# A change to a kernel

A Trainium2 kernel in raw Bass. Each change is traced through the code before it is run; then its result is given, and at the end why.

## The inputs

From the reference program:

~~~python
D_MODEL = 1024
BATCH = 1
SEQ = 512
DEPTH = 1
N_MEM = 256
MIX_WIDTH = D_MODEL
DA_WIDTH = MIX_WIDTH // 2
CV_WIDTH = MIX_WIDTH - DA_WIDTH
DA_HEADS = 4
DA_VDIM = DA_WIDTH // DA_HEADS
DA_QKDIM = DA_VDIM // 2
ROT_DIM = DA_QKDIM // 4
ROPE_THETA = 500000.0
Q_BLOCK = 128
CV_KERNEL = 31
X_HEADS = 4
X_HEAD_DIM = D_MODEL // X_HEADS
D_FF = 2816
FFN_KERNEL = 3
EPS = 1e-6
Q_COLS = DA_HEADS * 2 * DA_QKDIM
K_COLS = DA_HEADS * 2 * DA_QKDIM
V_COLS = DA_HEADS * DA_VDIM
CV_COLS = 2 * CV_WIDTH
IN_COLS = Q_COLS + K_COLS + V_COLS + CV_COLS
SB_HEADS = 8
SB_HEAD_DIM = 128
SB_WIDTH = SB_HEADS * SB_HEAD_DIM
SB_BLOCK = 128
GDN_HEADS = 8
GDN_HEAD_DIM = 128
GDN_WIDTH = GDN_HEADS * GDN_HEAD_DIM
GDN_CONV = 4
GDN_CHUNK = 64
PEER_HEADS = 8
PEER_N_KEYS = 128
PEER_N_EXPERTS = PEER_N_KEYS * PEER_N_KEYS
PEER_D_KEY = 256
PEER_HALF = PEER_D_KEY // 2
PEER_TOPK = 16
PEER_TOKEN_BLOCK = 128
IN_WIDTH = 3 * SB_WIDTH + 3 * GDN_WIDTH + GDN_WIDTH + 2 * GDN_HEADS + 2 * D_MODEL
def setup_inputs(seed=0):
    out = dict(first_inputs(seed))
    for name, value in second_inputs(seed + 1).items():
        if name != "x":
            out[name + "_2"] = value
    return out
def setup_inputs(seed=0):
    import zlib
    import numpy as np
    out = dict(_drawn_inputs(seed))
    spreads = {}
    factors = {'subln_g': 3.09,
     'cv_ln_g': 3.518,
     'cv_ln_b': 3.933,
     'norm_cross_g': 8.0,
     'norm_mem_g': 7.666,
     'norm_ffn_g': 2.794,
     'mix_norm_w_2': 2.962,
     'sb_q_norm_w_2': 25.807,
     'sb_k_norm_w_2': 25.842,
     'gdn_out_norm_w_2': 15.914,
     'ffn_norm_w_2': 26.24}
    for name, (base, spread) in spreads.items():
        noise = np.random.default_rng([zlib.crc32(name.encode()), seed]).standard_normal(out[name].shape)
        drawn = base * np.exp(spread * noise) if base else spread * noise
        out[name] = __import__('jax').numpy.asarray(drawn.astype(out[name].dtype))
    for name, factor in factors.items():
        out[name] = (out[name] * factor).astype(out[name].dtype)
    return out
~~~

## The kernel

This version passes the check below. Parts that the changes do not touch are left out, as marked.

~~~python
import math
from contextlib import ExitStack
import numpy as np
import concourse.bass as bass
from concourse import mybir
P = 128
F32 = mybir.dt.float32
F32R = mybir.dt.float32r
U32 = mybir.dt.uint32
I32 = mybir.dt.int32
ALU = mybir.AluOpType
ACT = mybir.ActivationFunctionType
AX = mybir.AxisListType.X
D = 1024
S = 512
KB = D // P
TB = S // P
NMEM = 256
MB = NMEM // P
EPS = 1e-6
TAPS = 31
FFB = 2816 // P
NH2 = 8
GROUPS = 16
EARLY = 12
BESIDE = (1, 1, 1, 2, 2, 2, 2, 5)
LATE = GROUPS - EARLY
TG = S // 32
NEG = -1e30
CONSTS = {}
# ... lines 31 to 35 left out
N_CONST = _at
PARAMS = {}
# ... lines 38 to 44 left out
N_PARAM = _at
TILE = {}
# ... lines 47 to 52 left out
N_TILES = _at
# ... lines 54 to 56 left out
    def put(name, a):
        o, n = CONSTS[name]
        c[:, o:o + n] = a
# ... lines 60 to 86 left out
    def __init__(self, eng, sem):
        self.eng, self.sem, self.n = eng, sem, 0
    def __call__(self, ins):
        ins.then_inc(self.sem, 1)
        self.n = self.n + 1
        self.eng.wait_ge(self.sem, self.n)
class Side:
    def __init__(self, eng, sems, barrier_name, others):
        self.eng, self.sems = eng, sems
        self.n = {}
        self.phase, self.me, self.others = 0, barrier_name, others
    def wait(self, name, k=1):
        self.n[name] = self.n.get(name, 0) + k
        self.eng.wait_ge(self.sems(name), self.n[name])
    def at(self, name, value):
        if value > 0:
            self.eng.wait_ge(self.sems(name), value)
    def made(self, name):
        k = self.n.get("made " + name, 0)
        self.n["made " + name] = k + 1
        return k
    def prime(self, name, k=1):
        self.eng.drain().then_inc(self.sems(name), k)
    def arrive(self):
        self.phase += 1
        self.eng.drain().then_inc(self.sems(self.me), 1)
    def meet(self):
        self.arrive()
        for o in self.others:
            self.eng.wait_ge(self.sems(o), self.phase)
def build(nc, a, first=True, second=True):
    with ExitStack() as ctx:
        sem_of = {}
        def sems(name):
            if name not in sem_of:
                sem_of[name] = ctx.enter_context(nc.semaphore(name))
            return sem_of[name]
        def sb(name, shape, dt=F32, on=None):
            return (on or ctx).enter_context(nc.sbuf_tensor("sb_" + name, shape, dt))
        ps = [ctx.enter_context(nc.psum_tensor(f"bank{i}", [P, 512], F32)) for i in range(8)]
# ... lines 127 to 138 left out
        def C(name, i=0, n=None):
            o, w = CONSTS[name]
            return cst[:, o + i:o + i + (n or w)]
        def PM(name, i=0, n=1):
            return par[:, PARAMS[name][0] + i:PARAMS[name][0] + i + n]
# ... lines 144 to 146 left out
        def over(spec, inner=()):
            with ExitStack() as e:
                got = {n: sb(n, s, d, on=e) for n, s, d in spec}
                for more in inner:
                    got.update(more())
            return got
        B = {}
# ... lines 154 to 162 left out
        B.update(over([("merged", [P, 8, S], F32)], (
# ... lines 164 to 167 left out
            lambda: over([("gq", [P, 8, S], F32)], (
# ... lines 169 to 172 left out
                lambda: over([("goH", [P, 8, S], F32R), ("goL", [P, 8, S], F32R), ("gg", [P, 8, S], F32)]))))))
        B.update(over([("slots", [P, 3, S], F32)], (
            lambda: over([("qp", [P, 16, S], F32), ("keys", [P, 16, P], F32), ("work", [P, 256], F32),
                          ("cand", [P, 256], F32), ("v12", [P, 2, 16], F32), ("i12", [P, 8, 2, 16], U32),
                          ("cv", [P, 8, 16], F32), ("ci", [P, 8, 16], U32), ("cc", [P, 2, 8, 16], U32),
                          ("cf", [P, 2, 8, 16], F32), ("if12", [P, 8, 2, 16], F32), ("eq", [P, 2048], F32),
                          ("eg", [P, 4, P], F32)]),
            lambda: over([("onehot", [P, 4, 4, P], F32), ("gated", [P, 4, 4, P], F32),
                          ("stage", [P, 2, P, 32], F32)]))))
# ... lines 182 to 186 left out
        W = a["weights"]
        Wl = W[0:n_loop].rearrange("(j s) p f -> j s p f", s=4)
        ident, ones = C("ident"), C("ones")
        def freed(t):
            past = min(max(t - TILE["down"], 0), 22)
            return t // 2 - past // 2
        def tile_ready(E, t, j=None, per=0):
            E.eng.wait_ge(sems(f"tile_done{t % 2}"), t // 2 + 1 if j is None else t // 2 + 1 + per * j)
        def emptied(E, t, j=None, per=0):
            v = freed(t) + 1
            E.eng.wait_ge(sems(f"bank_free{t % 2}"), v if j is None else v + per * j)
        def empties(ins, t):
            ins.then_inc(sems(f"bank_free{t % 2}"), 1)
        def bank(t, w=S):
            return ps[t % 2][:, 0:w]
        def square(E, x, w=S):
            i = E.made("sq")
            E.at("sq_used", i - 3)
            nc.scalar.activation(sq[:, i % 4, 0:w], x, ACT.Square).then_inc(sems("sq_ready"), 1)
        def norm_act(E, groups, nk, src, nt=TB, split=False, squared=False, when=None, **_):
            w = nt * P
            for g in range(0 if squared else groups):
                for k in range(nk):
                    if when:
                        when(k)
                    square(E, src(g, k), w)
            root_act(E, groups * nt)
            if split:
                for g in range(groups):
                    for k in range(nk):
                        hi_part(E, split(g, k)[0], w)
        def root_act(E, m):
            E.wait("var_ready")
            nc.scalar.activation(st[:, 1, 0:m], st[:, 0, 0:m], ACT.Sqrt).then_inc(sems("std_ready"), 1)
        def sum_block(E, first, g=0, nt=TB):
            if first:
                E.at("var_ready", E.made("norm"))
            E.wait("sq_ready")
            i = E.made("sq")
            for t in range(nt):
                o = g * nt + t
                mm = nc.tensor.matmul(ps[2][:, o:o + 1], sq[:, i % 4, t * P:(t + 1) * P], ones[:, 0:1],
                                      start=(first and t == 0), stop=True, skip_group_check=True)
            mm.then_inc(sems("sq_used"), 1)
        def norm_pe(E, groups, nk, src, nt=TB, summed=False, **_):
            w = nt * P
            for g in range(0 if summed else groups):
                for k in range(nk):
                    sum_block(E, g == 0 and k == 0, g, nt)
            for g in range(groups):
                spread_pe(E, w)
        def spread_pe(E, w=S):
            i = E.made("rb")
            E.wait("diag_ready")
            E.at("rb_used", i - 1)
            nc.tensor.matmul(ps[3 + i % 2][:, 0:w], ones, dg[:, i % 2, 0:w],
                             start=True, stop=True).then_inc(sems("rb_ready"), 1)
        def norm_dve(E, chain, groups, nk, src, gain, scale, nt=TB, split=None, dst=None, each="lo_ready"):
            w = nt * P
            root_dve(E, chain, groups, nk, scale, nt)
            diagonal(E, 0, nt)
            held = []
            for g in range(groups):
                if g + 1 < groups:
                    diagonal(E, g + 1, nt)
                spread_out(E, g, nk, src, gain, w, split, dst, each, held)
        def root_dve(E, chain, groups, nk, scale, nt=TB):
            m = groups * nt
            v = nc.vector
            E.wait("sq_used", groups * nk)
            v.tensor_scalar(st[:, 0, 0:m], ps[2][:, 0:m], scale, EPS, ALU.mult, ALU.add).then_inc(sems("var_ready"), 1)
            E.wait("std_ready")
            chain(v.reciprocal(st[:, 2, 0:m], st[:, 1, 0:m]))
            chain(v.tensor_tensor(st[:, 3, 0:m], st[:, 2, 0:m], st[:, 2, 0:m], ALU.mult))
            chain(v.tensor_tensor(st[:, 3, 0:m], st[:, 3, 0:m], st[:, 0, 0:m], ALU.mult))
            chain(v.tensor_scalar(st[:, 3, 0:m], st[:, 3, 0:m], -0.5, 1.5, ALU.mult, ALU.add))
            chain(v.tensor_tensor(st[:, 4, 0:m], st[:, 2, 0:m], st[:, 3, 0:m], ALU.mult))
        def diagonal(E, g, nt=TB):
            i = E.made("diag")
            E.at("rb_ready", i - 1)
            nc.vector.tensor_tensor(dg[:, i % 2, 0:nt * P].rearrange("p (a b) -> p a b", b=P),
                                    ident.unsqueeze(1).to_broadcast([P, nt, P]),
                                    st[:, 4, g * nt:(g + 1) * nt].unsqueeze(2).to_broadcast([P, nt, P]),
                                    ALU.mult).then_inc(sems("diag_ready"), 1)
# ... lines 271 to 295 left out
        def norm_beside_pe(E, b, k):
            for n in (2 * (b % 4), 2 * (b % 4) + 1) if k == 6 else ():
                if b < 4:
                    sum_block(E, n == 0, n)
                else:
                    spread_pe(E)
        def norm_beside_act(E, b, src):
            for g in (2 * b, 2 * b + 1) if b < 4 else ():
                square(E, src(g, 0))
        def norm_beside_dve(E, chain, b, groups, nk, src, gain, scale, dst):
            if b == 4:
                root_dve(E, chain, groups, nk, scale)
                diagonal(E, 0)
            for g in (2 * b - 8, 2 * b - 7) if b >= 4 else ():
                if g + 1 < groups:
                    diagonal(E, g + 1)
                spread_out(E, g, nk, src, gain, S, None, dst, None, None)
        def hi_part(E, H, w=S):
            E.wait("v_ready")
            i = E.made("v")
            nc.scalar.activation(H, tmp[:, i % 4, 0:w], ACT.Copy).then_inc(sems("hi_ready"), 1)
        def lo_part(E, what, w=S, name="lo_ready"):
            i, (H, L) = what
            E.wait("hi_ready")
            nc.vector.tensor_tensor(L, tmp[:, i % 4, 0:w], H.bitcast(F32), ALU.subtract).then_inc(sems(name), 1)
        HS = lambda g, k: (hH[:, k, :], hL[:, k, :])
        X = lambda g, k: xT[:, k, :]
        def main_norm(name):
            return dict(groups=1, nk=KB, src=X, gain=lambda g, k: PM(name, k), scale=1.0 / D, split=HS, each="h_ready")
        def beside(name, gain, scale):
            at = lambda g, k: B[name][:, g, :]
            return dict(groups=8, nk=1, src=at, dst=at, gain=gain, scale=scale)
        NORMS = {
# ... lines 329 to 351 left out
        G = [{}, {}]
# ... lines 353 to 357 left out
        LEVELS = 7
        X_BANK, Y_BANK = (6, 4), (7, 5)
        col = lambda x: slice(x * P, (x + 1) * P)
        def second_pe(E, products, products_and_sums, parts_ready, one_tile, turn, h_hi, h_lo):
# ... lines 362 to 365 left out
            def tiles_beside_norm(name, at=0, after=None):
                for b in range(8):
                    one_tile(TILE[name] + at + b, h_hi, h_lo, ready=lambda k: norm_beside_pe(E, b, k))
                    if after and b:
                        after(b - 1)
                if after:
                    after(7)
            def turn_values(b):
                emptied(E, TILE["sb_qkv"] + 16 + b)
                E.at("sbv_turned", b - 1)
                for t in range(TB):
                    mm = turn(ps[5 + b % 2][:, t * P:(t + 1) * P], B["sbv"][:, b, t * P:(t + 1) * P])
                mm.then_inc(sems("sbv_turn"), 1)
            tiles_beside_norm("sb_qkv", 8)
# ... lines 380 to 383 left out
            def sb_scores(h, kb):
                E.at("sb_L", TB * h - kb)
                E.at("sb_ls", TB * h - kb)
                nc.tensor.matmul(ps[4 + kb][:, 0:qw[kb]], B["sbk"][:, h, kb * P:(kb + 1) * P],
                                 B["sbq"][:, h, kb * P:S], start=True, stop=True).then_inc(sems("sb_z"), 1)
            def sb_sums(h, kb):
                E.at("sb_L", TB * h + TB - kb)
                E.at("sb_la", TB * h - kb)
                if kb == TB - 1:
                    E.at("sb_o_copied", h - 1)
                mm = nc.tensor.matmul(ps[kb][:, 0:qw[kb]], C("low"), B["Lp"][:, offs[kb]:offs[kb] + qw[kb]],
                                      start=True, stop=True)
                for later in range(kb + 1, TB):
                    mm = nc.tensor.matmul(ps[kb][:, P * (later - kb):qw[kb]], ones,
                                          B["Lp"][:, offs[later]:offs[later] + qw[later]],
                                          start=False, stop=True, skip_group_check=True)
                mm.then_inc(sems("sb_S"), 1)
# ... lines 401 to 424 left out
            for t in range(TB):
                mm = turn(ps[5][:, t * P:(t + 1) * P], tmp[:, 0, t * P:(t + 1) * P])
            mm.then_inc(sems("ba_turned"), 1)
            products("gdn_qkv", 8, h_hi, h_lo)
# ... lines 429 to 433 left out
            E.meet()
            for tb in range(TB):
                ts = slice(tb * P, (tb + 1) * P)
                E.at("gd_end", 2 * tb)
                for c in range(2):
                    g = G[c]
                    E.at("gd_setup", 2 * tb + c)
                    for x in range(4):
                        turn(ps[0][:, col(x)], B["gk"][:, 4 * c + x, ts])
                    for x in range(4):
                        mm = turn(ps[1][:, col(x)], B["gv"][:, 4 * c + x, ts])
                    mm.then_inc(sems("gd_turned"), 1)
                    for y in range(2):
# ... lines 447 to 452 left out
                    mm.then_inc(sems("gd_kk"), 1)
                for lv in range(LEVELS):
                    for c in range(2):
                        g = G[c]
                        E.wait("gd_N")
                        if lv == 0 and c == 1:
                            E.at("gd_setup", 2 * tb + 2)
                        if lv:
                            E.wait("gd_T")
                            E.at("gd_R", 14 * tb + 2 * (lv - 1) + c + 1)
                        for x in range(4):
                            mm = pe.matmul(ps[X_BANK[c]][:, col(x)], g["N"][:, x], g["T"][:, x] if lv else ident,
                                           start=True, stop=True)
                        mm.then_inc(sems("gd_X"), 1)
                    for c in range(2 if lv else 0):
                        g = G[c]
                        E.wait("gd_Xc")
                        if lv < LEVELS - 1:
                            for x in range(4):
                                mm = pe.matmul(ps[Y_BANK[c]][:, col(x)], g["R"][:, x], g["X"][:, x], start=True, stop=True)
                            mm.then_inc(sems("gd_Y"), 1)
                        for x in range(4):
                            mm = pe.matmul(ps[X_BANK[c]][:, col(x)], g["X"][:, x], g["R"][:, x], start=True, stop=True)
                        mm.then_inc(sems("gd_YT"), 1)
                for c in range(2):
                    for x in range(4):
                        mm = pe.matmul(ps[c][:, col(x)], B["gk"][:, 4 * c + x, ts], B["state"][:, 4 * c + x], start=True, stop=True)
                    mm.then_inc(sems("gd_kS"), 1)
                for c in range(2):
                    g = G[c]
                    E.wait("gd_rhs")
                    for x in range(4):
                        mm = pe.matmul(ps[2 + c][:, col(x)], g["R"][:, x], g["N"][:, x], start=True, stop=True)
                    mm.then_inc(sems("gd_v"), 1)
                for c in range(2):
                    g = G[c]
                    E.wait("gd_vc")
                    for x in range(4):
                        pe.matmul(ps[4 + c][:, col(x)], B["state"][:, 4 * c + x], g["er"][:, x], start=True, stop=False)
                        mm = pe.matmul(ps[4 + c][:, col(x)], g["X"][:, x], g["aT"][:, x], start=False, stop=True)
                    mm.then_inc(sems("gd_o"), 1)
                    for x in range(4):
                        mm = pe.matmul(ps[6 + c][:, col(x)], g["kw"][:, x], g["X"][:, x], start=True, stop=True)
                    mm.then_inc(sems("gd_S"), 1)
            E.arrive()
            tiles_beside_norm("z")
            products("gate_gdn", 8, h_hi, h_lo)
            E.at("gz_done", 8)
            products("branch_gdn", 8, lambda k: B["goH"][:, k, :], lambda k: B["goL"][:, k, :])
            E.arrive()
            products_and_sums("out2", ready=lambda k: E.wait("merged_parts"))
            norm_pe(E, summed=True, **NORMS["ffn2"])
            E.arrive()
            products("wq", 16, h_hi, h_lo, ready=parts_ready)
            E.meet()
            t0 = TILE["peer"]
            pe.wait_ge(sems("keys_in"), 16)
            def key_scores(u):
                tb, h = u // 8, u % 8
                E.at("tk_read", 2 * (u - 1))
                for c in range(2):
                    mm = pe.matmul(ps[2 + u % 2][:, c * P:(c + 1) * P], B["qp"][:, 2 * h + c, tb * P:(tb + 1) * P],
                                   B["keys"][:, 2 * h + c, :], start=True, stop=True)
                mm.then_inc(sems("tk_scores"), 1)
            def turn_slots(tb):
                for c in range(3):
                    E.wait("tk_expert")
                    E.at("slots_copied", 3 * tb + c)
                    turn(ps[4][:, 0:P], B["eg"][:, c]).then_inc(sems("slots_turned"), 1)
            n = 0
            key_scores(0)
            for u in range(32):
                if u + 1 < 32:
                    key_scores(u + 1)
                for _ in range(BESIDE[u % 8]):
                    one_tile(t0 + n, h_hi, h_lo)
                    n += 1
                if u % 8 == 0 and u:
                    turn_slots(u // 8 - 1)
            turn_slots(3)
            E.meet()
            E.prime("gb_product")
            with pe.Fori(0, TG) as j:
                for r in range(8):
                    pe.wait_ge(sems("gb_rows"), 8 * j + (r + 1))
                    pe.wait_ge(sems("gb_copied"), 8 * j + max(r - 2, 1))
                    for x in range(4):
                        mm = pe.matmul(ps[2 + r % 4][:, x * P:(x + 1) * P], B["gated"][:, r % 4, x], B["onehot"][:, r % 4, x],
                                       start=True, stop=True)
                    mm.then_inc(sems("gb_product"), 1)
                    if r % 4 == 3:
                        one_tile(t0 + n + r // 4, h_hi, h_lo, S, j, 2)
            E.arrive()
            def v_tile(t, z, before, j, step, per_turn):
                def weighed(k):
                    if before is not None:
                        m = before + k + 2
                        pe.wait_ge(sems("pz_ready"), m + per_turn * j)
                one_tile(t, lambda k: B["pzH"][:, z, k, :], lambda k: B["pzL"][:, z, k, :], S, j, step, ready=weighed)
            t0 += 8 * EARLY
            with pe.Fori(0, LATE) as j:
                for e in range(8):
                    one_tile(t0 + e, h_hi, h_lo, S, j, 16)
                for d in range(8):
                    v_tile(t0 + 8 + d, 0, 0 if d == 0 else None, j, 16, 8)
            t0 += 16 * LATE
            with pe.Fori(0, EARLY // 2) as j:
                for i in range(2):
                    for d in range(8):
                        v_tile(t0 + 8 * i + d, 1 - i, 8 * (LATE + i) if d == 0 else None, j, 16, 16)
            E.meet()
        def second_act(E, eng, copy_tiles, squares_behind):
            if not first:
                eng.wait_ge(sems("x_in"), 16)
            def normed(k):
                if first and k < KB - 1:
                    E.wait("x_normed")
                elif first:
                    E.at("rb_used", 1 + 1 + 4 + 1 + 1 + 1 + 1)
            norm_act(E, when=normed, **NORMS["mix2"])
            E.meet()
            copy_tiles("sb_qkv", 8, lambda b: B["sbq"][:, b, :])
            for at, name, norm in ((8, "sbk", "sb_q"), (16, "sbv", "sb_k")):
                emptied(E, TILE["sb_qkv"] + at - 2)
                emptied(E, TILE["sb_qkv"] + at - 1)
                for b in range(8):
                    norm_beside_act(E, b, NORMS[norm]["src"])
                    copy_tiles("sb_qkv", 1, lambda _: B[name][:, b, :], at=at + b)
                    if b == 3:
                        root_act(E, 8 * TB)
            E.meet()
            for h in range(NH2 + 2):
                if h < NH2:
                    t_all = sb_t[h % 2]
# ... lines 587 to 594 left out
                if h >= 2:
                    E.wait("sb_o")
                    act.activation(B["sbq"][:, h - 2, :], ps[3][:, :], ACT.Copy).then_inc(sems("sb_o_copied"), 1)
                if 1 <= h <= NH2:
                    for kb in reversed(range(TB)):
# ... lines 600 to 604 left out
            for h in range(NH2):
                act.activation(B["oH"][:, h, :], B["sbq"][:, h, :], ACT.Copy).then_inc(sems("hi_ready"), 1)
            E.meet()
            copy_tiles("gate_sb", 8, lambda b: B["merged"][:, b, :], func=ACT.Sigmoid)
# ... lines 609 to 619 left out
            for i in range(25):
# ... lines 621 to 625 left out
                if 8 <= i < 24:
                    if i % 8 < 4:
                        E.at("g_silu", i // 8 * 8 - 8 + 2 * (i % 8) + 2)
                    norm_beside_act(E, i % 8, NORMS["l2_q" if i < 16 else "l2_k"]["src"])
                if i < 24:
                    t = TILE["gdn_qkv"] + i
                    tile_ready(E, t)
                    E.at("gconv", i - 3)
                    empties(act.activation(B["gpad"][:, i % 4, 3:S + 3], bank(t), ACT.Copy), t)
                if 8 <= i < 24 and i % 8 == 3:
                    root_act(E, 8 * TB)
                if 1 <= i <= 24:
                    E.at("gconv", i)
                    to = B[("gq", "gk", "gv")[(i - 1) // 8]][:, (i - 1) % 8, :]
                    act.activation(to, to, ACT.Silu).then_inc(sems("g_silu"), 1)
            E.meet()
            bank4 = lambda m: ps[m][:, :].rearrange("p (x t) -> p x t", x=4)
            for tb in range(TB):
                for c in range(2):
                    g = G[c]
                    E.at("gd_rows", 2 * (2 * tb + c) + 1)
                    E.at("gd_end", 2 * tb)
                    act.activation(g["er"], bank4(4), ACT.Exp).then_inc(sems("gd_er"), 1)
                    E.wait("gd_dT")
                    act.activation(g["X"], g["X"], ACT.Exp).then_inc(sems("gd_dTe"), 1)
                for lv in range(1, LEVELS):
                    for c in range(2):
                        E.at("gd_X", 14 * tb + 2 * lv + c + 1)
                        act.activation(G[c]["X"], bank4(X_BANK[c]), ACT.Copy).then_inc(sems("gd_Xc"), 1)
                for c in range(2):
                    E.wait("gd_v")
                    act.activation(G[c]["X"], bank4(2 + c), ACT.Copy).then_inc(sems("gd_vc"), 1)
            E.meet()
            for b in range(9):
                if b < 8:
                    norm_beside_act(E, b, NORMS["gdn"]["src"])
                    copy_tiles("z", 1, lambda _: B["gg"][:, b, :], at=b, func=ACT.Silu)
                if b == 3:
                    root_act(E, 8 * TB)
                for g in (2 * b - 10, 2 * b - 9) if b >= 5 else ():
                    E.at("gz", g + 1)
                    act.activation(B["goH"][:, g, :], B["gq"][:, g, :], ACT.Copy).then_inc(sems("hi_ready"), 1)
            copy_tiles("gate_gdn", 8, lambda b: B["gg"][:, b, :], func=ACT.Sigmoid)
            for b in range(8):
                E.wait("merged")
                act.activation(hH[:, b, :], B["merged"][:, b, :], ACT.Copy).then_inc(sems("hi_ready"), 1)
            E.meet()
            squares_behind("out2")
            norm_act(E, squared=True, **NORMS["ffn2"])
            eng.dma_start(B["keys"][:], a["keys"].rearrange("n d k -> d n k")).then_inc(sems("keys_in"), 16)
            E.meet()
            copy_tiles("wq", 16, lambda b: B["qp"][:, b, :])
            E.meet()
            t0 = TILE["peer"]
            def early_gelu(n, slot, used, at, j=None, per=0):
                t = t0 + n
                tile_ready(E, t, j, per)
                if j is not None or used:
                    eng.wait_ge(sems(f"spilled{slot}"), 16 * used if j is None else 16 * used + 16 * j)
                act.activation(sq[:, slot, :], bank(t), ACT.Gelu).then_inc(sems(f"bank_free{t % 2}"), 1)
                emptied(E, t, j, per)
                eng.dma_start(at, sq[:, slot, :]).then_inc(sems(f"spilled{slot}"), 16)
            def keep_slots(tb):
                for c in range(3):
                    E.wait("slots_turned")
                    act.activation(B["slots"][:, c, tb * P:(tb + 1) * P], ps[4][:, 0:P], ACT.Copy).then_inc(sems("slots_copied"), 1)
            n = 0
            for u in range(32):
                for _ in range(BESIDE[u % 8]):
                    early_gelu(n, n % 4, n // 4, acts[n])
                    n += 1
                if u % 8 == 0 and u:
                    keep_slots(u // 8 - 1)
                if u % 8 == 7:
                    E.wait("tk_centred")
                    act.activation(B["cv"][:], B["cv"][:], ACT.Exp).then_inc(sems("tk_exp"), 1)
            keep_slots(3)
            E.meet()
            E.prime("gb_copied")
            for jj in range(2):
                E.prime(f"stage_out{jj}", 16)
            acts4 = acts.rearrange("(a b) p t -> a b p t", b=4)
            with eng.Fori(0, TG // 2) as j:
                for jj in range(2):
                    for r in range(8):
                        eng.wait_ge(sems("gb_product"), 16 * j + (8 * jj + r + 2))
                        if r == 0:
                            eng.wait_ge(sems(f"stage_out{jj}"), 16 * j + 16)
                        ins = act.activation(B["stage"][:, jj, :, 4 * r:4 * r + 4].rearrange("p e t -> p t e"),
                                             ps[2 + r % 4][:, :].rearrange("p (t e) -> p t e", t=4), ACT.Copy)
                        ins.then_inc(sems("gb_copied"), 1)
                        if r % 4 == 3:
                            b = 2 * jj + r // 4
                            early_gelu(n + b, b, n // 4, acts4[bass.ds(j + n // 4, 1), b].rearrange("o p t -> p (o t)"), j, 2)
                    eng.wait_ge(sems("gb_copied"), 16 * j + (8 * jj + 9))
                    eng.dma_start(gates.rearrange("(j s) p e t -> j s p (e t)", s=2)[bass.ds(j, 1), jj].rearrange("o p f -> p (o f)"),
                                  B["stage"][:, jj].rearrange("p e t -> p (e t)")).then_inc(sems(f"stage_out{jj}"), 16)
            for jj in range(2):
                eng.wait_ge(sems(f"stage_out{jj}"), 16 * (TG // 2) + 16)
            for b in range(4):
                eng.wait_ge(sems(f"spilled{b}"), 16 * 2 * EARLY)
            E.meet()
            t0 += 8 * EARLY
            by_group = gates.rearrange("g p (n e) t -> n p g (e t)", e=8)
            with eng.Fori(0, LATE) as j:
                eng.wait_ge(sems("pz_v"), 8 * j + 1)
                eng.dma_start(B["Gt"][:], by_group[bass.ds(j + EARLY, 1)].rearrange("o p g f -> p (o g) f")).then_inc(
                    sems("gates_in"), 16)
                for e in range(8):
                    t = t0 + e
                    tile_ready(E, t, j, 8)
                    n = 8 * j + e
                    if e >= 2:
                        eng.wait_ge(sems("pz_v"), n)
                    act.activation(sq[:, e % 2, :], bank(t), ACT.Gelu).then_inc(sems(f"bank_free{t % 2}"), 1)
                    if e >= 1:
                        eng.wait_ge(sems("pz_v"), n + 1)
                        act.activation(B["pzH"][:, 0, e - 1, :], tmp[:, (e - 1) % 4, :], ACT.Copy).then_inc(sems("pz_hi"), 1)
                eng.wait_ge(sems("pz_v"), 8 * j + 9)
                act.activation(B["pzH"][:, 0, 7, :], tmp[:, 3, :], ACT.Copy).then_inc(sems("pz_hi"), 1)
            gh = gates.rearrange("g p (n f e) t -> n f p g (e t)", f=2, e=4)
            ah = acts.rearrange("(n f e) p t -> n f p e t", f=2, e=4)
            def load_half(i, f, j=None):
                m = 8 * (LATE + i - 1) + 4 * f + 4 + 1
                eng.wait_ge(sems("pz_v"), m if j is None else m + 16 * j)
                gsrc = gh[i, f] if j is None else gh[bass.ds(2 * j + i, 1), f].rearrange("o p g x -> p (o g) x")
                asrc = ah[i, f] if j is None else ah[bass.ds(2 * j + i, 1), f].rearrange("o p e t -> p (o e) t")
                eng.dma_start(B["Gt"][:, :, 4 * f:4 * f + 4, :].rearrange("p g e t -> p g (e t)"), gsrc).then_inc(sems(f"half_in{f}"), 16)
                eng.dma_start(B["Ga"][:, 4 * f:4 * f + 4, :], asrc).then_inc(sems(f"half_in{f}"), 16)
            def early_hi(i, j=None, load=None):
                for e in range(8):
                    m = 8 * (LATE + i) + e + 2
                    eng.wait_ge(sems("pz_v"), m if j is None else m + 16 * j)
                    act.activation(B["pzH"][:, (i + 1) % 2, e, :], tmp[:, e % 4, :], ACT.Copy).then_inc(sems("pz_hi"), 1)
                    if load is not None and e % 4 == 3:
                        load_half(load, e // 4, j)
# ... lines 762 to 769 left out
        def second_dve(E, eng, chain, add_tiles):
# ... lines 771 to 856 left out
            wide = lambda ap: ap.unsqueeze(1).to_broadcast(bc)
            for tb in range(TB):
                ts = slice(tb * P, (tb + 1) * P)
                gs = lambda m, c: B["ga"][:, m, tb, 4 * c:4 * c + 4].unsqueeze(2).to_broadcast(bc)
                def next_level(c, lv):
                    g = G[c]
                    v.tensor_tensor(g["N"], g["LT"], wide(C("levels", lv * P, P)), ALU.mult).then_inc(sems("gd_N"), 1)
                for c in range(2):
                    g = G[c]
                    h = slice(4 * c, 4 * c + 4)
                    E.at("gd_rows", 2 * (2 * tb + c))
                    v.tensor_tensor(d4(0), wide(C("upi")), gs(1, c), ALU.mult).then_inc(sems("gd_diag"), 1)
                    v.tensor_tensor(d4(1), wide(ident), gs(0, c), ALU.mult).then_inc(sems("gd_diag"), 1)
# ... lines 870 to 881 left out
                    chain(v.tensor_tensor(g["aT"], g["aT"], wide(C("upi")), ALU.mult))
                    E.at("gd_rows", 2 * (2 * tb + c) + 2)
                    v.tensor_tensor(g["LT"], g["LT"], bank4(5), ALU.mult).then_inc(sems("gd_setup"), 1)
                    E.wait("gd_setup")
                    next_level(c, 0)
                for lv in range(LEVELS):
                    for c in range(2):
                        g = G[c]
                        E.at("gd_X", 14 * tb + 2 * lv + c + 1)
                        if lv == 0:
                            v.tensor_tensor(g["T"], wide(ident), bank4(X_BANK[c]), ALU.subtract).then_inc(sems("gd_T"), 1)
                            v.tensor_tensor(g["R"], wide(ident), g["N"], ALU.subtract).then_inc(sems("gd_R"), 1)
                            E.at("gd_R", 14 * tb + c + 1)
                        if lv < LEVELS - 1:
                            next_level(c, lv + 1)
# ... lines 897 to 917 left out
            def gated_lo(g):
                E.wait("hi_ready")
                v.tensor_tensor(B["goL"][:, g, :], B["gq"][:, g, :], B["goH"][:, g, :].bitcast(F32), ALU.subtract).then_inc(sems("gz_done"), 1)
# ... lines 921 to 931 left out
            def merged_lo(b):
                E.wait("hi_ready")
                v.tensor_tensor(hL[:, b, :], B["merged"][:, b, :], hH[:, b, :].bitcast(F32), ALU.subtract).then_inc(sems("merged_parts"), 1)
# ... lines 935 to 950 left out
            for u in range(32):
                tb, h = u // 8, u % 8
                E.wait("tk_scores")
                for c in range(2):
# ... lines 955 to 978 left out
                eq = B["eq"][:].rearrange("p (n i) -> p n i", i=16)
                E.at("slots_turned", 3 * tb)
                for c in range(2):
                    E.at("tk_expert", 3 * tb + c)
                    chain(v.tensor_tensor(eq, B["cf"][:, c].rearrange("p h s -> p (h s)").unsqueeze(2).to_broadcast([P, P, 16]),
                                          C("iota", 0, 16).unsqueeze(1).to_broadcast([P, P, 16]), ALU.is_equal))
                    e4 = B["eq"][:].rearrange("p (h s i) -> p h s i", h=8, i=16)
                    chain(v.tensor_tensor(e4, e4, B["if12"][:, :, c].unsqueeze(2).to_broadcast([P, 8, 16, 16]), ALU.mult))
                    v.tensor_reduce(B["eg"][:, c], eq, AX, ALU.add).then_inc(sems("tk_expert"), 1)
                cvs = B["cv"][:]
                chain(v.tensor_copy(B["eg"][:, 3, 0:8], B["cv"][:, :, 0]))
                v.tensor_tensor(cvs, cvs, B["eg"][:, 3, 0:8].unsqueeze(2).to_broadcast([P, 8, 16]), ALU.subtract).then_inc(sems("tk_centred"), 1)
                E.wait("tk_exp")
                chain(v.tensor_reduce(B["eg"][:, 3, 8:16], cvs, AX, ALU.add))
                chain(v.reciprocal(B["eg"][:, 3, 16:24], B["eg"][:, 3, 8:16]))
                v.tensor_tensor(B["eg"][:, 2].rearrange("p (h s) -> p h s", h=8), cvs,
                                         B["eg"][:, 3, 16:24].unsqueeze(2).to_broadcast([P, 8, 16]), ALU.mult).then_inc(sems("tk_expert"), 1)
            E.meet()
            with eng.Fori(0, TG) as j:
                e1 = B["slots"][:, 0].rearrange("p (j r x) -> p j r x", j=TG, x=4)
                for r in range(8):
                    eng.wait_ge(sems("gb_product"), 8 * j + max(r - 2, 1))
                    v.tensor_tensor(B["onehot"][:, r % 4], C("iota").unsqueeze(1).to_broadcast(bc),
                                    e1[:, bass.ds(j, 1), r].rearrange("p o x -> p (o x)").unsqueeze(2).to_broadcast(bc), ALU.is_equal)
                    for x in range(4):
                        at = lambda c: B["slots"][:, c].rearrange("p (j n) -> p j n", j=TG)[:, bass.ds(j, 1), 4 * r + x]
                        ins = v.tensor_scalar(B["gated"][:, r % 4, x], C("iota"), at(1), at(2), ALU.is_equal, ALU.mult)
                    ins.then_inc(sems("gb_rows"), 1)
# ... lines 1007 to 1059 left out
        ENGINES = ("pe", "act", "dve")
        def side(eng, me):
            return Side(eng, sems, f"{me}_idle", [f"{o}_idle" for o in ENGINES if o != me])
# ... lines 1063 to 1083 left out
            def split_tile(s, t, landed, used, done):
                pool.wait_ge(sems(f"raw_in{s}"), landed)
                if t is None or t >= 2:
                    pool.wait_ge(sems(f"tile_done{s % 2}"), used)
                nc.gpsimd.tensor_tensor(cell[:, 0:1], cell[:, 1:2], cell[:, 1:2], ALU.add)
                nc.gpsimd.tensor_scalar(wH[:, s % 2, :], raw[:, s, :], 1.0, 0.0, ALU.mult, ALU.add).then_inc(
                    sems("weights_hi"), 1)
                pool.wait_ge(sems("weights_hi"), done)
                nc.gpsimd.tensor_tensor(wL[:, s % 2, :], raw[:, s, :], wH[:, s % 2, :].bitcast(F32),
                                        ALU.subtract).then_inc(sems("weights_split"), 1)
# ... lines 1094 to 1101 left out
        def _(pe):
            E = side(pe, "pe")
            def three(out, w, H, L, k, w_slot, start, stop):
                c = slice(P * k, P * k + P)
                pe.matmul(out, wH[:, w_slot, c], H, start=start, stop=False)
                pe.matmul(out, wH[:, w_slot, c], L, start=False, stop=False)
                return pe.matmul(out, wL[:, w_slot, c], H, start=False, stop=stop)
            def one_tile(t, H, L, w=S, j=None, step=0, ready=None):
                def plus(n, per):
                    return n if j is None else n + per * j
                pe.wait_ge(sems("weights_split"), plus(t + 1, step))
                if t >= 2 or j is not None:
                    pe.wait_ge(sems(f"bank_free{t % 2}"), plus(freed(t), step // 2))
                for k in range(8):
                    if ready:
                        ready(k)
                    mm = three(bank(t, w), w, H(k), L(k), k, t % 2, k == 0, k == 7)
                mm.then_inc(sems(f"tile_done{t % 2}"), 1)
            def parts_ready(k):
                if k < KB - 1:
                    E.wait("h_ready")
                else:
                    E.at("rb_used", E.n["made rb"])
# ... lines 1125 to 1137 left out
            def products_and_sums(name, ready=None):
                for b in range(KB + 2):
                    if b < KB:
                        one_tile(TILE[name] + b, h_hi, h_lo, ready=None if b else ready)
                    if b >= 2:
                        sum_block(E, b == 2)
            def turn(out, in_):
                return nc.tensor.transpose(out, in_, ident)
            h_hi = lambda k: hH[:, k, :]
            h_lo = lambda k: hL[:, k, :]
            pe.wait_ge(sems("consts_in"), 32)
            if first:
# ... lines 1150 to 1152 left out
                for b in range(8):
# ... lines 1154 to 1158 left out
                    for m in range(MB):
                        mm = turn(ps[5 + b % 2][:, m * P:(m + 1) * P], B["vmT"][:, b % 4, m * P:(m + 1) * P])
                    mm.then_inc(sems("mem_turn"), 1)
                norm_pe(E, summed=True, **NORMS["mix"])
# ... lines 1163 to 1165 left out
                def exchange(b):
                    emptied(E, TILE["in_qkv"] + b)
                    E.at("roped", b - 1)
                    nc.tensor.matmul(ps[3 + b % 2][:, :], C("swap"), B["qkT"][:, b, :], start=True,
                                     stop=True).then_inc(sems("swapped"), 1)
# ... lines 1171 to 1173 left out
                for b in range(4):
                    emptied(E, TILE["in_qkv"] + 8 + b)
                    E.at("v_copied", b - 1)
                    for t in range(TB):
                        mm = turn(ps[5 + b % 2][:, t * P:(t + 1) * P], B["vT"][:, b, t * P:(t + 1) * P])
                    mm.then_inc(sems("v_turned"), 1)
                E.meet()
                units = [(h, i) for h in range(4) for i in range(TB)]
                def scores(u):
                    h, i = units[u]
                    E.at("probs", 2 * (u - 2))
                    for c in range(2):
                        r = slice(64 * c, 64 * c + 64)
                        nc.tensor.matmul(ps[2 * (u % 3) + c][:, 0:P * (i + 1)],
                                                  B["qkT"][r, h, i * P:(i + 1) * P],
                                                  B["qkT"][r, 4 + h, 0:P * (i + 1)], start=True, stop=True).then_inc(sems("scores"), 1)
                scores(0)
                scores(1)
                for u in range(len(units) + 1):
                    if u + 2 < len(units):
                        scores(u + 2)
                    if u < len(units):
                        E.wait("att")
                        E.at("attT", u)
                        for kb in range(units[u][1] + 1):
                            mm = turn(ps[6][:, kb * P:(kb + 1) * P], B["att"][:, u % 2, kb * P:(kb + 1) * P])
                        mm.then_inc(sems("att_turned"), 1)
                    if u >= 1:
# ... lines 1202 to 1217 left out
                def mixed(k):
                    if k < 4:
                        E.at("rb_used", spread - 3 + k)
                    else:
                        E.wait("conv_parts")
# ... lines 1223 to 1226 left out
                for u in range(17):
# ... lines 1228 to 1237 left out
                    if u >= 1:
# ... lines 1239 to 1242 left out
                        for m in range(MB):
                            mm = turn(ps[4 + w % 2][:, m * P:(m + 1) * P], B["px"][:, w % 2, m * P:(m + 1) * P])
                        mm.then_inc(sems("att_turned"), 1)
                        if i == TB - 1:
# ... lines 1247 to 1277 left out
            if second:
                second_pe(E, products, products_and_sums, parts_ready, one_tile, turn, h_hi, h_lo)
            else:
                E.meet()
        @block.scalar
        def _(eng):
            E = side(eng, "act")
            eng.wait_ge(sems("consts_in"), 32)
            def copy_tiles(name, n, to, w=S, at=0, func=ACT.Copy):
                for b in range(n):
                    t = TILE[name] + at + b
                    tile_ready(E, t)
                    empties(act.activation(to(b), bank(t, w), func), t)
            def squares_behind(name):
                for b in range(KB):
                    emptied(E, TILE[name] + b)
                    square(E, xT[:, b, :])
            if first:
# ... lines 1296 to 1301 left out
                for b in range(8):
# ... lines 1303 to 1306 left out
                    tile_ready(E, t)
                    empties(act.activation(B["vmT"][:, b % 4, :], bank(t, NMEM), ACT.Copy), t)
                norm_act(E, squared=True, **NORMS["mix"])
                E.meet()
# ... lines 1311 to 1320 left out
                for b in range(4):
                    E.wait("v_turned")
                    act.activation(B["vtok"][:, :, b * P:(b + 1) * P],
                                            ps[5 + b % 2][:, :].rearrange("p (t d) -> p t d", t=TB), ACT.Copy).then_inc(sems("v_copied"), 1)
                E.meet()
                units = [(h, i) for h in range(4) for i in range(TB)]
                def probabilities(u):
                    w = P * (units[u][1] + 1)
                    E.at("att", u - 1)
                    for c in range(2):
                        E.wait("row_max")
                        act.activation(B["p"][:, u % 2, c, 0:w], ps[2 * (u % 3) + c][:, 0:w], ACT.Exp,
                                                bias=ss[:, u % 2, 2 + c:3 + c], scale=0.125,
                                                accum_out=ss[:, u % 2, 4 + c:5 + c]).then_inc(sems("probs"), 1)
                probabilities(0)
                for u, (h, i) in enumerate(units):
# ... lines 1337 to 1339 left out
                    E.at("pv", u - 1)
                    act.activation(B["attT"][:, u % 2, 0:P * (i + 1)], ps[6][:, 0:P * (i + 1)], ACT.Copy).then_inc(sems("attT"), 1)
                    if u and i == 0:
                        E.at("pv", u)
                        act.activation(B["oT"][:, h - 1, :], ps[7][:, :], ACT.Copy).then_inc(sems("oT"), 1)
                E.at("pv", len(units))
                act.activation(B["oT"][:, 3, :], ps[7][:, :], ACT.Copy).then_inc(sems("oT"), 1)
                E.meet()
                norm_act(E, **NORMS["heads"])
# ... lines 1349 to 1354 left out
                for k in range(4):
                    E.at("silu", k + 1)
                    act.activation(hH[:, 4 + k, :], B["cacc"][:, k, :], ACT.Copy).then_inc(sems("hi_ready"), 1)
                E.meet()
                squares_behind("out")
# ... lines 1360 to 1362 left out
                for u in range(17):
# ... lines 1364 to 1369 left out
                    if u >= 1:
# ... lines 1371 to 1374 left out
                        act.activation(B["pxT"][:, h % 2, :, i * P:(i + 1) * P],
                                                ps[4 + w % 2][:, 0:NMEM].rearrange("p (m t) -> p m t", m=MB),
                                                ACT.Copy).then_inc(sems("attT"), 1)
                        if i == TB - 1:
                            for b in range(2):
                                E.wait("xo")
                                act.activation(hH[:, 2 * h + b, :], ps[6 + b][:, :], ACT.Copy).then_inc(sems("xo_hi"), 1)
                E.meet()
                squares_behind("co")
                norm_act(E, squared=True, **NORMS["ffn"])
                E.meet()
                for i in range(FFB + 2):
                    if i < FFB:
                        for c in range(2):
                            t = TILE["up"] + 2 * i + c
                            tile_ready(E, t)
                            E.at("ffn_conv", 2 * (i - 2) + c + 1)
                            empties(act.activation(B["uab"][:, i % 2, c, 2:S + 2], bank(t), ACT.Copy), t)
                    if 1 <= i <= FFB:
                        E.at("ffn_conv", 2 * (i - 1) + 2)
# ... lines 1395 to 1410 left out
        def _(eng):
            E = side(eng, "dve")
            chain = Chain(eng, sems("dve_step"))
            eng.wait_ge(sems("consts_in"), 32)
            def add_tiles(name, n=8):
                for b in range(n):
                    t = TILE[name] + b
                    tile_ready(E, t)
                    empties(v.tensor_tensor(xT[:, b, :], xT[:, b, :], bank(t), ALU.add), t)
            if first:
# ... lines 1421 to 1470 left out
                BEFORE, BEHIND = 72, 4 * TAPS - 3 * len(units)
# ... lines 1472 to 1480 left out
                def maxima(u):
                    i = units[u][1]
                    for c in range(2):
                        b = ps[2 * (u % 3) + c]
                        E.wait("scores")
                        chain(v.tensor_tensor(b[:, i * P:(i + 1) * P], b[:, i * P:(i + 1) * P], C("causal"), ALU.add))
                        chain(v.tensor_reduce(ss[:, u % 2, c:c + 1], b[:, 0:P * (i + 1)], AX, ALU.max))
                        v.tensor_scalar(ss[:, u % 2, 2 + c:3 + c], ss[:, u % 2, c:c + 1], -0.125, None, ALU.mult).then_inc(sems("row_max"), 1)
# ... lines 1489 to 1578 left out
def pack(w):
    k, m = w.shape
    return w.reshape(k // P, P, m // P, P).transpose(2, 1, 0, 3).reshape(m // P, P, k)
def columns(v, n):
    return np.asarray(v).reshape(n, P).T
def first_weights(i):
    w_in, ckv, up, down = i["w_in"][0], i["w_ckv"][0], i["w_up"][0], i["w_down"][0]
    u = pack(w_in[:, 1536:])
    ups = pack(up)
    pairs = lambda t, n: np.stack([t[:n], t[n:]], 1).reshape(2 * n, P, D)
    downs = down.reshape(FFB, P, 8, P).transpose(2, 0, 1, 3).reshape(22, 8, P, P).transpose(0, 2, 1, 3).reshape(22, P, D)
    return [pack(ckv), pairs(u, 4), pack(w_in[:, :1536]), pack(i["w_out"][0]), pack(i["w_cq"][0]),
            pack(i["w_co"][0]), pairs(ups, FFB), downs]
def parameters(i):
    one = lambda v, n: columns(v, n)
    taps = lambda w, n: np.asarray(w).reshape(w.shape[0], n, P).transpose(2, 1, 0).reshape(P, -1)
    rows = lambda v: np.broadcast_to(np.asarray(v).reshape(1, -1), (P, np.asarray(v).size))
    got = [one(i["norm_mix_g"], 8), one(i["norm_cross_g"], 8), one(i["norm_mem_g"], 8), one(i["norm_ffn_g"], 8),
           one(i["norm_final_g"], 8), one(i["mix_norm_w_2"], 8), one(i["ffn_norm_w_2"], 8), one(i["subln_g"], 1),
           taps(i["cv_dw_w"][0], 4), one(i["cv_dw_b"], 4), one(i["cv_ln_g"], 4), one(i["cv_ln_b"], 4),
           taps(i["ffn_dw_w"][0], 44), one(i["sb_q_norm_w_2"], 1), one(i["sb_k_norm_w_2"], 1),
           taps(i["gdn_conv_w_2"][0], 24), one(i["gdn_out_norm_w_2"], 1),
           rows(i["lam_q1"]), rows(i["lam_k1"]), rows(i["lam_q2"]), rows(i["lam_k2"]),
           rows(i["gdn_a_log_2"]), rows(i["gdn_dt_bias_2"])]
    return np.concatenate(got, 1)
def second_weights(i):
    w = i["w_in_2"][0]
    ba = np.concatenate([w[:, 7168:7184], np.zeros((D, P - 16), w.dtype)], 1)
    u = i["peer_u_2"][0].reshape(GROUPS, 8, P, KB, P).transpose(0, 1, 4, 3, 2).reshape(GROUPS, 8, P, D)
    d = i["peer_v_2"][0].reshape(GROUPS, 8, P, KB, P).transpose(0, 3, 2, 1, 4).reshape(GROUPS, 8, P, D)
    peer = [u[:EARLY].reshape(-1, P, D), np.concatenate([u, d], 1)[EARLY:].reshape(-1, P, D), d[:EARLY].reshape(-1, P, D)]
    return [pack(w[:, :3072]), pack(w[:, 7184:8208]), pack(i["w_branch_sb_2"][0]), pack(ba), pack(w[:, 3072:6144]),
            pack(w[:, 6144:7168]), pack(w[:, 8208:9232]), pack(i["w_branch_gdn_2"][0]), pack(i["w_out_2"][0]),
            pack(i["peer_w_q_2"][0])] + peer
def laid_out(i):
    keys = np.stack([i["peer_keys1_2"][0], i["peer_keys2_2"][0]], 1)
    return {
        "weights": np.concatenate(first_weights(i) + second_weights(i)),
        "consts": constants(),
        "params": np.ascontiguousarray(parameters(i)),
        "xT": np.ascontiguousarray(i["x"][0].T),
        "memT": np.ascontiguousarray(i["mem"][0].T),
        "pos": np.ascontiguousarray(i["positions"][0]),
        "keys": np.ascontiguousarray(keys.transpose(0, 1, 3, 2).reshape(2 * NH2, P, P)),
    }
def kernel(**inputs):
# ... lines 1625 to 1628 left out
    a = {k: nc.dram_tensor(f"in_{k}", v.shape, mybir.dt.from_np(v.dtype), kind="ExternalInput").ap()
         for k, v in arrays.items()}
    a["out"] = nc.dram_tensor("out_xT", (D, S), F32, kind="ExternalOutput").ap()
    a["gates"] = nc.dram_tensor("gates", (TG, P, P, 32), F32, kind="Internal").ap()
    a["acts"] = nc.dram_tensor("acts", (8 * EARLY, P, S), F32, kind="Internal").ap()
# ... lines 1634 to 1637 left out
~~~

## The check

Each version is built for the chip and then run in the instruction-level simulator with its race detector on. The run must end, and the outputs must be finite and agree with the reference within bounds. A version can fail by a data race, a semaphore race, a deadlock, NaN or inf, wrong values, a read of memory that it has not written, or a refusal by the build. The simulator fills memory that was never written with NaN and refuses most reads of bytes that still belong to an earlier tile. The race detector takes semaphore waits and drains, with what follows from them, as order. Queue order serves between TensorE's matmuls and transposes, except in the row-tile case below; on another engine it does not order a compute instruction's write after an earlier compute instruction's read, whatever the distance. It also counts as data races, when nothing orders them, two engines on one PSUM bank and 32-partition quadrant, reads included; two matmuls from different row tiles of one tiling mode into one bank and quadrant; and two Pool instructions in which different Q7 cores both read or both write the same 16 partitions, the cores being counted from each operand's start partition. A wait on an engine's compute instruction covers its earlier compute instructions. Most reads of SBUF or PSUM bytes last written under another tensor's name are refused, padding included.

## Change 1, to the kernel above

~~~diff
--- before.py
+++ after.py
@@ -515,10 +515,10 @@
                                    B["keys"][:, 2 * h + c, :], start=True, stop=True)
                 mm.then_inc(sems("tk_scores"), 1)
             def turn_slots(tb):
+                E.at("slots_copied", 3 * tb)
                 for c in range(3):
                     E.wait("tk_expert")
-                    E.at("slots_copied", 3 * tb + c)
-                    turn(ps[4][:, 0:P], B["eg"][:, c]).then_inc(sems("slots_turned"), 1)
+                    turn(ps[4][:, c * P:(c + 1) * P], B["eg"][:, c]).then_inc(sems("slots_turned"), 1)
             n = 0
             key_scores(0)
             for u in range(32):
@@ -688,7 +688,7 @@
             def keep_slots(tb):
                 for c in range(3):
                     E.wait("slots_turned")
-                    act.activation(B["slots"][:, c, tb * P:(tb + 1) * P], ps[4][:, 0:P], ACT.Copy).then_inc(sems("slots_copied"), 1)
+                    act.activation(B["slots"][:, c, tb * P:(tb + 1) * P], ps[4][:, c * P:(c + 1) * P], ACT.Copy).then_inc(sems("slots_copied"), 1)
             n = 0
             for u in range(32):
                 for _ in range(BESIDE[u % 8]):
~~~

### Trace

1. The diff, hunk by hunk.
- Hunk 1, `turn_slots` on TensorE: the per-trip wait `E.at("slots_copied", 3 * tb + c)` is replaced by one `E.at("slots_copied", 3 * tb)` ahead of the loop. The transpose output moves from `ps[4][:, 0:P]` to `ps[4][:, c * P:(c + 1) * P]`. It touches bank 4, `B["eg"][:, c]`, `tk_expert`, `slots_turned` and `slots_copied`.
- Hunk 2, `keep_slots` on ScalarE: the copy source moves from `ps[4][:, 0:P]` to `ps[4][:, c * P:(c + 1) * P]`. The destination `B["slots"][:, c, tb * P:(tb + 1) * P]` and both semaphores are unchanged.

2. Are the new operands legal? `ps[4]` is `[P, 512]` F32, one 2 KiB bank. The slices are columns 0–127, 128–255 and 256–383, bytes 0–1535 of each partition, all inside the bank. Each start is a multiple of 4 bytes, and `eg` is F32, so the transpose writes 4-byte elements. No allocation is added.

3. Does each copy read bytes written for it? ScalarE runs `E.wait("slots_turned")`, which raises its count by one per trip, so copy (tb, c) waits for `slots_turned >= 3*tb + c + 1`. TensorE increments `slots_turned` on the transpose itself, and transpose (tb, c) is increment number 3*tb + c + 1. For tb=0 the values are 1, 2, 3, for tb=2 they are 7, 8, 9, and for tb=3 they are 10, 11, 12. Writer and reader use the same slice `c * P:(c + 1) * P` under the name `bank4`. The read after write is ordered by that wait.

4. Does a later transpose spoil an earlier slice's data? The Trainium skill, "PSUM — Partial Sum Buffer", states that a first matmul clears the written-bits of the bank but leaves the data, and that several transposes packed into one bank are sound because nothing accumulates. Slice 0 keeps its values while slices 1 and 2 are written.

5. Is reuse across token blocks ordered? Transpose (1, 0) follows `slots_copied >= 3`, transpose (2, 0) follows `>= 6`, and transpose (3, 0) follows `>= 9`. For tb=0, `at` skips the value 0, as the old line did for c=0. Each value counts all three copies of the previous block, and the increments sit on the activations. The write after read between blocks is therefore closed by the hoisted line.

6. What did the removed waits order inside one block? Take tb=0.
- Old code: transpose c=1 waited for `slots_copied >= 1` and c=2 for `>= 2`, so TensorE and ScalarE alternated on bank 4.
- New code: transpose c=1 has only `E.wait("tk_expert")`, value 2, and c=2 has value 3. Copy c=0 has only `slots_turned >= 1`.
- Both transpose (0, 1) and copy (0, 0) follow transpose (0, 0). A link between the two would have to come through VectorE.

7. Does `tk_expert` carry that link? The increment to 2 sits on `v.tensor_reduce(B["eg"][:, c], eq, AX, ALU.add)` for c=1. The printed VectorE waits before it, those inside `chain` aside, are `E.wait("tk_scores")`, `E.at("slots_turned", 3 * tb)` and `E.at("tk_expert", 3 * tb + c)`; none names `slots_copied`. The increment to 3 follows `E.wait("tk_exp")`. ScalarE issues that Exp at u=7, while `keep_slots(0)` comes at u=8, so the Exp precedes the copy and covers nothing of it. Lines 955 to 978 of the VectorE loop are left out. In the other direction, copy (0, 0) needs only `slots_turned >= 1`, and the `early_gelu` before it at u=8 waits on a `one_tile` that TensorE issues before `turn_slots(0)`. Neither order exists in the printed lines.

8. Do disjoint columns make the pair harmless? The transpose writes all 128 partitions of bank 4 at columns 128–255, and the copy reads all 128 partitions at columns 0–127, so all four quadrants are shared. The same skill page states that two engines on one bank and quadrant collide even at disjoint columns, and that guarding must go by bank rather than address. The check counts such a pair as a data race. The unordered pairs per block are copy 0 with transposes 1 and 2, and copy 1 with transpose 2. They recur at tb=1, tb=2 and at `turn_slots(3)` after the loop.

9. Remaining places. The change removes waits on TensorE and keeps one that the old code already made at c=0, so no cycle is added. The increment totals stay at 12 each for `slots_turned` and `slots_copied`, each from a single engine. VectorE's overwrite of `eg` is still held by `E.at("slots_turned", 3 * tb)`. The scores use `ps[2 + u % 2]` and the tiles use `ps[t % 2]`, which leaves bank 4 to these two functions in this phase.

10. Weighing. The build has no ground for refusal, the addresses match, and the semaphore counts hold. The one fault found is the missing semaphore order between ScalarE's read of `ps[4][:, 0:128]` and TensorE's write of `ps[4][:, 128:256]`, first met at tb=0, u=8. The order is absent whatever the schedule, so the race detector is expected to report a PSUM bank conflict on bank 4 before any output is compared.

Verdict before the run: it fails with a data race (chance of passing: 4 in 100).

### Result

The version failed with a data race.

~~~text
PsumBankConflict: PSUM bank conflict (core 0): Activation READ(bank4) and the earlier PE WRITE(bank4) both use PSUM bank 4, partitions 0-31, and nothing orders them: the earlier instruction is PE instruction #7917 and engine Activation is only synchronized with PE instructions through #7915.
Prior Instruction I-6998 :  PE Matmult wait:S[tk_expert]>=3 out=[dt.float32@bank4_set+256:[[512, 128], [1, 128]]] in=[dt.float32@sb_consts_set:[[1921, 128], [1, 128]], dt.float32@sb_eg_set+256:[[512, 128], [1, 128]]] start_tensor_calc=True stop_tensor_calc=True is_transpose=True tile_size=(128, 128) tile_position=(0, 0)  update:S[slots_turned]++1
Current Instruction I-11227 : ACT Activation wait:S[slots_turned]>=1 out=[dt.float32@sb_slots_set:[[1536, 128], [1, 128]]] in=[dt.float32@bank4_set:[[512, 128], [1, 128]], 0, 1, 0] func=ActivationFunctionType.Copy  update:S[slots_copied]++1
~~~

## Trying a fix

Steps 6 to 8 found this: I-6998 is transpose c=2 at `bank4_set+256`, behind `tk_expert>=3`; I-11227 is copy c=0, behind `slots_turned>=1` only. The repair can put every copy of a block after all three transposes; one wait in `keep_slots` does so and keeps the hoisted `slots_copied` wait.

~~~diff
--- before.py
+++ after.py
@@ -687,6 +687,6 @@
                 eng.dma_start(at, sq[:, slot, :]).then_inc(sems(f"spilled{slot}"), 16)
             def keep_slots(tb):
+                E.wait("slots_turned", 3)
                 for c in range(3):
-                    E.wait("slots_turned")
                     act.activation(B["slots"][:, c, tb * P:(tb + 1) * P], ps[4][:, c * P:(c + 1) * P], ACT.Copy).then_inc(sems("slots_copied"), 1)
             n = 0
~~~

Copies of block tb now wait for `slots_turned >= 3*tb + 3`, and the next block's transposes for `slots_copied >= 3*tb + 3`, so bank 4 passes whole between the engines. The waits reach 12 at the last block, as before. The new risk is a cycle: transpose c=2 needs the third `tk_expert`, which needs the Exp of u=7, but ScalarE issues that before `keep_slots` at u=8 or after the loop. Nothing else looks hidden. Chance of passing: 96 in 100.

The patched version passed the check.

The run confirms that one `E.wait("slots_turned", 3)` ahead of the copies closes the conflict without a deadlock; the patched version was not run on a chip. It cures the fault and keeps both hunks. It gives up any overlap of copies 0 and 1 with the later transposes of their block, which one shared bank rules out anyway. The printed lines show no other place to mend.

## Why change 1 failed

The deciding rule is in the message and in the Trainium skill, "PSUM — Partial Sum Buffer", which agree: two engines on one bank and quadrant collide even at disjoint columns. Before the change, `E.at("slots_copied", 3 * tb + c)` made TensorE and ScalarE alternate on bank 4.

A chip would be harmed whenever the two overlap: that page reports status 1004 and mostly wrong data for the reader (not run on a chip).

The trace in hindsight. Step 8 decided it, on the missing order found in steps 6 and 7; all three hold. The reported pair, copy 0 with transpose 2, is among those listed in step 8; step 10 named copy 0 with transpose 1, which the message does not report. Step 7 noted left-out VectorE lines; the message settles that they do not order transpose 2 after copy 0. The trace named no second fault, and the patched version met none.

To carry over. When a change drops waits between two engines' accesses of PSUM, reads included, by moving them to different columns, check whether the slices share a PSUM bank and quadrant; every unordered pair of the two engines there is a conflict.
